# A change to a kernel

A Trainium2 kernel in raw Bass. Each change is traced through the code before it is run; then its result is given, and at the end why.

## The inputs

From the reference program:

~~~python
D_MODEL = 1024
BATCH = 1
SEQ = 512
DEPTH = 2
GRID_W = 64
EPS = 1e-6
Q_BLOCK = 128
ROPE_THETA = 10000.0
NEG_INF = -1e30
N_GROUPS = 4
GROUP_WIDTH = D_MODEL // N_GROUPS
MIX_WIDTH = N_GROUPS * GROUP_WIDTH
D_FF = 256 * ((8 * D_MODEL // 3 + 255) // 256)
NA_HEAD_DIM = 64
NA_HEADS = GROUP_WIDTH // NA_HEAD_DIM
NA_KH = 8
NA_KW = 16
MLA_HEADS = 4
MLA_V = GROUP_WIDTH // MLA_HEADS
MLA_NOPE = 64
MLA_ROPE = 32
MLA_Q_RANK = D_MODEL // 4
MLA_KV_RANK = D_MODEL // 8
DIFF_HEADS = 4
DIFF_V = GROUP_WIDTH // DIFF_HEADS
DIFF_QK = DIFF_V // 2
GQA_HEADS = 4
GQA_KV_HEADS = 2
GQA_DIM = GROUP_WIDTH // GQA_HEADS
T5_BUCKETS = 32
T5_MAX_DIST = 128
A_IN = 3 * NA_HEADS * NA_HEAD_DIM
B_IN = MLA_Q_RANK + MLA_KV_RANK + MLA_ROPE
C_IN = 3 * DIFF_HEADS * DIFF_V
D_IN = (GQA_HEADS + 2 * GQA_KV_HEADS) * GQA_DIM
IN_WIDTH = A_IN + B_IN + C_IN + D_IN
IN_SPLITS = [A_IN, A_IN + B_IN, A_IN + B_IN + C_IN]
DEPTH_2 = 1
D_MIX = D_MODEL
D_GROUP = D_MIX // 4
HEAD_DIM = 64
def setup_inputs(seed=0):
    out = dict(first_inputs(seed))
    for name, value in second_inputs(seed + 1).items():
        if name != "x":
            out[name + "_2"] = value
    return out
def setup_inputs(seed=0):
    import zlib
    import numpy as np
    out = dict(_drawn_inputs(seed))
    spreads = {}
    factors = {'na_q_norm': 2.801,
     'na_k_norm': 3.006,
     'mla_q_lat_norm': 3.06,
     'mla_q_norm': 3.273,
     'mla_k_norm': 2.911,
     'diff_q_norm': 3.804,
     'diff_k_norm': 3.815,
     'gqa_q_norm': 3.039,
     'b_forget_2': 46.28,
     'rwkv_w2_2': 8.0,
     'rwkv_a0_2': 4.501,
     'rwkv_a2_2': 4.441,
     'rwkv_ln_g_2': 5.867,
     'rwkv_ln_b_2': 8.0,
     'lru_conv_b_2': 4.053,
     'lru_b_a_2': 64.0,
     'lru_b_x_2': 50.524}
    for name, (base, spread) in spreads.items():
        noise = np.random.default_rng([zlib.crc32(name.encode()), seed]).standard_normal(out[name].shape)
        drawn = base * np.exp(spread * noise) if base else spread * noise
        out[name] = jnp.asarray(drawn.astype(out[name].dtype))
    for name, factor in factors.items():
        out[name] = (out[name] * factor).astype(out[name].dtype)
    return out
~~~

## The kernel

This version passes the check below. Parts that the changes do not touch are left out, as marked.

~~~python
from contextlib import ExitStack
import numpy as np
import concourse.bass as bass
from concourse import mybir
F32 = mybir.dt.float32
F32R = mybir.dt.float32r
ALU = mybir.AluOpType
ACT = mybir.ActivationFunctionType
AX = mybir.AxisListType
P = 128
D = 1024
S = 512
# ... lines 13 to 18 left out
KD = D // P
KF = F // P
T = S // P
HEADS = 4
HD = G // HEADS
NA_KH, NA_KW = 8, 16
NOPE, ROPE = 64, 32
QKD = NOPE + ROPE
# ... lines 27 to 51 left out
assert KH % 2 and KD % 2 == 0
COLS = {}
for _name, _n in (("mix_norm", KD), ("ffn2_norm", KD), ("final_norm", KD), ("na_q_norm", 1),
                  ("na_k_norm", 1), ("mla_q_lat_norm", 2), ("mla_kv_lat_norm", 1), ("diff_q_norm", 1),
                  ("diff_k_norm", 1), ("diff_subln", 1), ("na_beta", 2), ("mla_beta", 2), ("gqa_beta", 2)):
    COLS[_name] = sum(n for _, n in COLS.values()), _n
N_COLS = sum(n for _, n in COLS.values())
ROWS = {}
for _name, _n in (("mla_q_norm", QKD), ("mla_k_norm", QKD), ("gqa_q_norm", HD), ("gqa_k_norm", HD),
                  ("diff_lambda", 4 * DQK), ("lambda_init", 1), ("one_less_init", 1)):
    ROWS[_name] = sum(n for _, n in ROWS.values()), _n
N_ROWS = sum(n for _, n in ROWS.values())
SEGS = [(NA_QK, 0, 8, HD), (C_Q, 8, 1, Q_RANK), (C_Q + Q_RANK, 9, 1, KV_RANK), (DF_QK, 10, 16, DQK),
        (GQ_QK, 26, 6, HD)]
N_SEG = 32
T5_W = S + S - P
NA_M = 2 * NA_KH - 2
def attention_units():
    units = []
    for mixer in ("na", "diff", "gqa", "mla"):
        for h in range(HEADS):
            for i in range(T):
                units += [(mixer, h, i)] if mixer != "diff" else [(mixer, 2 * h, i), (mixer, 2 * h + 1, i)]
    return units
UNITS = attention_units()
N_U = len(UNITS)
OUTPUTS = [u for u, x in enumerate(UNITS) if x[0] != "diff" or x[1] % 2]
N_OUT = len(OUTPUTS)
PAIRS = [u for u in OUTPUTS if UNITS[u][0] == "diff"]
assert PAIRS[0] % 2 == 1
MIXERS = ["na", "diff", "gqa", "mla"]
MIX_AT = {"na": 0, "mla": 1, "diff": 2, "gqa": 3}
MIX_END = {m: max(u for u, x in enumerate(UNITS) if x[0] == m) for m in MIXERS}
GN_SUM, GN_ROOT, GN_SCALE, GN_TURN, GN_COPY = 0, T, T + 1, T + 3, T + 4
# ... lines 86 to 106 stand in the diff
    kinds = [TURN_FREED.get(k, "y") for k, _, _ in TURNS[0:n + 1]]
    return kinds[n], kinds.count(kinds[n])
RW_LORA = 32
CONV_W = 4
LRU_C = 8.0
GN_EPS = 64e-5
FORGET = 4 * G
SB_AT = FORGET + HEADS
RW_AT = SB_AT + 4 * G
LORA_AT = RW_AT + 3 * G
RG_AT = LORA_AT + 2 * RW_LORA
LX_AT = RG_AT + G
LG_AT = LX_AT + G
IN2_W = LG_AT + G
IN2_PANELS = ([[(a * G, G)] for a in range(4)] + [[(SB_AT + a * G, G)] for a in range(4)] +
              [[(RW_AT + a * G, G)] for a in range(3)] + [[(LORA_AT, 2 * RW_LORA), (FORGET, P - 2 * RW_LORA)]] +
              [[(a, G)] for a in (RG_AT, LX_AT, LG_AT)])
PAN2_OUT = len(IN2_PANELS)
TOK_V, TOK_FG, TOK_SV, TOK_SG, TOK_RG = (j * G for j in range(5))
FQ_T, FK_T, SQ_T, SK_T, LX_T, LG_T = 10, 12, 14, 16, 18, 20
# ... lines 127 to 129 left out
IN2_STEPS = [(n, kind, at, t) for n, (kind, at) in enumerate(IN2_KINDS)
             for t in range({"tok": T, "lora": 1}.get(kind, 2))]
N_IN2 = len(IN2_STEPS)
IN2_TOK = [m for m, x in enumerate(IN2_STEPS) if x[1] == "tok"]
IN2_FEAT = [m for m, x in enumerate(IN2_STEPS) if x[1] != "tok"]
COLS2 = {}
for _name, _n in (("final_g_2", KD), ("rwkv_mu_2", 7), ("rwkv_w0_2", 2), ("rwkv_a0_2", 2),
                  ("rwkv_k_k_2", 2), ("rwkv_k_a_2", 2), ("rwkv_r_k_2", 2), ("lru_conv_w_2", 2 * CONV_W),
                  ("lru_conv_b_2", 2), ("lru_b_a_2", 2), ("lru_b_x_2", 2), ("lru_lambda_2", 2), ("b_forget_2", 1)):
    COLS2[_name] = sum(n for _, n in COLS2.values()), _n
N_COLS2 = sum(n for _, n in COLS2.values())
# ... lines 141 to 143 left out
assert 1 << LEVELS == CHUNK
SMALL = {}
for _name, _n in (("levels", LEVELS * P), ("strict_T", P), ("incl_T", P), ("causal_add", P), ("strict_add", P),
                  ("strict_mul", P), ("head_ones", P), ("head_sel", 2 * HEADS), ("chunk_keep", S),
                  ("ln_g", G), ("ln_b", G), ("lora_w", G), ("w_a", P), ("w_x", P)):
    SMALL[_name] = sum(n for _, n in SMALL.values()), _n
N_SMALL_CONST = SMALL["ln_g"][0]
assert sum(SMALL["w_x"]) <= HEADS * NA_M * GRID_W
# ... lines 152 to 158 left out
assert BESIDE["features"] < N_FOX + 2
def at_layer(l, per_layer, n):
    return l * per_layer + n
def build_program(nc, A, out):
    ctx = ExitStack()
    with ctx:
        place = [(nc.sbuf_base + 63) // 64 * 64]
        def sb(name, shape, dtype=F32, at=None):
            size = 4 * int(np.prod(shape[1:]))
            if at is None:
                at = place[0]
                place[0] += (size + 31) // 32 * 32
            return nc.alloc_sbuf_tensor_at(name, shape, dtype, offset=at)
# ... lines 172 to 178 left out
        spare = sb("spare", [P, 4, S], F32, h_lo_at + 4 * (KD - 4) * S)
# ... lines 180 to 218 left out
        assert (NA_T * S >= 4 * PAN) and NA_T + 4 == KF
# ... lines 220 to 225 left out
        def squares_row(g, t):
            return spare[:, t, :] if g == "gqa" else (probs if t < 2 else probsT)[:, t % 2, :]
# ... lines 228 to 234 left out
        def mix_gain(mixer, j):
            return col("diff_subln") if mixer == "diff" else col(mixer + "_beta", j)
# ... lines 237 to 432 left out
        def lat_weights():
            uq = raw[:, PAN_LAT % 2, 0:2 * HEADS * QKD].rearrange("p (k n) -> p k n", k=2)
            return uq, raw[:, PAN_LAT % 2, 2 * HEADS * QKD:2 * HEADS * QKD + HEADS * P]
# ... lines 436 to 445 left out
        def _(sp):
# ... lines 447 to 453 left out
            def load_gate_up(l, f, i, tile, more=0):
                take(l, i, more)
                for j, w in enumerate((w_gate[f], w_up[f])):
# ... lines 457 to 464 left out
            def load_columns(l, i, w, pieces):
                take(l, i)
                n = sum(m for _, m in pieces)
# ... lines 468 to 475 left out
            def load_ffn(l, f):
                for half in range(2):
                    first = ffn_first(f, half)
                    with sp.Fori(0, KH // 2) as i:
                        for c in range(2):
                            load_gate_up(l, f, first + c, i * 2 + half * KH + c, i)
                    load_gate_up(l, f, first + KH - 1, half * KH + KH - 1)
                    with sp.Fori(0, KD // 2) as i:
                        for c in range(2):
                            load_down(l, f, first + KH + c, half, i * 2 + c, i)
            with sp.Fori(0, DEPTH) as l:
                load_ffn(l, 1)
                for n, piece in enumerate(IN_CHUNKS):
# ... lines 489 to 498 left out
            for n, pieces in enumerate(IN2_PANELS):
# ... lines 500 to 517 left out
        def _(pool):
# ... lines 519 to 545 left out
        def _(pe):
# ... lines 547 to 568 left out
            def product(to, left, right, n, ready=None):
                for k in range(n):
                    if ready is not None:
# ... lines 572 to 595 left out
            def ffn(l, f):
                c = 0 if f == 1 else 2
                n_norm = at_layer(l, 4, c)
                for half in range(2):
                    first, g = ffn_first(f, half), hid_at(l, f, half)
                    if half == 0:
                        gate_up(l, first, 0, g, ready=operand(l, c))
                        root_sums(n_norm)
                    with pe.Fori(0, KH // 2) as i:
                        for c in range(2):
                            j = c + 1 - half
                            gate_up(l, first + j, j % 2, g + i * 2 + j, i)
                    if half == 1:
                        gate_up(l, first + KH - 1, 0, g + KH - 1)
                    d = down_at(l, f, half)
                    with pe.Fori(0, KD // 2) as i:
                        for c in range(2):
                            down(l, first + KH + c, c, d + i * 2 + c, g + KH, i)
            def project(l):
                for n, (a, w) in enumerate(IN_CHUNKS):
                    i = PAN_IN + n
                    for t in range(T):
                        if n == NA_TURN_PANEL + t // 2:
                            turn(l, t)
# ... lines 620 to 628 left out
            def turn(l, n):
                kind, t, _ = TURNS[n]
                if n >= 2:
                    freed, count = turns_freed(n - 2)
                    pe.wait_ge({"turn": turn_copied, "up": up_copied, "y": y_split}[freed],
                               at_layer(l, {"turn": N_TP, "up": 2 * T, "y": 2 * len(MIXERS)}[freed], count))
                b = bank[MISC + n % 2]
                if kind == "up":
                    latents_up(l, b, *divmod(t, 2)).then_inc(turned, 1)
                    return
                if kind in GROUPS:
                    order = list(GROUPS).index(kind)
                    pe.wait_ge(prepared, at_layer(l, (len(GROUPS) + 2) * T, order * T + t + 1))
                    a, m = GROUPS[kind][0][0], {"lat": 3, "gqa": 3}.get(kind, 4)
                    parts = [proj[:, t, a + j * P:a + (j + 1) * P] for j in range(m)]
                elif kind == "mla":
                    pe.wait_ge(prepared, at_layer(l, (len(GROUPS) + 2) * T, len(GROUPS) * T + t + 1))
                    a = (MQ_AT, MK_AT)[t % 2]
                    parts = [proj[:, t // 2, a + h * QKD:a + (h + 1) * QKD] for h in range(HEADS)]
                else:
                    mixer = MIXERS.index(kind[2:])
                    pe.wait_ge(gn_scaled, at_layer(l, len(MIXERS), mixer + 1))
                    parts = [mixed[:, mixer % 2, i, t * P:(t + 1) * P] for i in range(T)]
                for j, part in enumerate(parts):
                    last = pe.transpose(b[0:part.shape[1], j * P:(j + 1) * P], part, ident[:, :])
                last.then_inc(turned, 1)
            def latents_up(l, b, t, j):
                if t == 0 and j == 0:
                    pe.wait_ge(raw_loaded[PAN_LAT % 2], (used(l, PAN_LAT) + 1) * 32)
                    pe.wait_ge(turn_copied, at_layer(l, N_TP, turns_freed(turn_at("lat", T - 1))[1]))
# ... lines 659 to 661 left out
                for k in range(2):
                    last = pe.matmul(b[:, 0:HEADS * QKD], lat_T[:, k, t * P:(t + 1) * P], uq[:, k, :],
                                     start=(k == 0), stop=(k == 1))
                return last
            def operands(mixer, h, i):
                cut = slice(i * P, (i + 1) * P)
                if mixer == "na":
                    q, k, b, n = NA_T + h // 2, NA_T + 2 + h // 2, h % 2 * HD, HD
                elif mixer == "diff":
                    q, k, b, n = DF_T + h // 4, DF_T + 2 + h // 4, h % 4 * DQK, DQK
                elif mixer == "gqa":
                    q, k, b, n = GQ_T + h % 2, GQ_T + 2, h // 2 * HD, HD
                else:
                    q, k, b, n = ML_T + h, ML_T + HEADS + h, 0, QKD
                return qk_T[b:b + n, q, cut], qk_T[b:b + n, k, :]
            def values(mixer, h, t):
                a = {"na": NA_V + h * HD, "diff": DF_V + h // 2 * HD, "gqa": GQ_V + h // 2 * HD,
                     "mla": KV_AT + h * P + NOPE}[mixer]
                return proj[:, t, a:a + HD]
            def attention(l):
                pe.wait_ge(proj_copied, at_layer(l, N_PROJ, N_PROJ))
                for step in range(N_U + GN_COPY):
                    u = step
                    if u < N_U:
# ... lines 686 to 688 left out
                        if u == 0 or UNITS[u - 1][0] != mixer:
                            last = turn_at(mixer, 2 * T - 1 if mixer == "mla" else T - 1)
                            pe.wait_ge(turn_copied, at_layer(l, N_TP, turns_freed(last)[1]))
                        q, k = operands(*UNITS[u])
                        pe.matmul(bank[SCORE + u % 2][:, :], q, k, start=True, stop=True).then_inc(scores_done, 1)
                    if step - 2 in OUTPUTS:
                        u, v = step - 2, OUTPUTS.index(step - 2)
                        if u in PAIRS:
                            pe.wait_ge(pair_ready, at_layer(l, len(PAIRS), PAIRS.index(u) + 1))
                        elif u >= N_U - 2:
                            pe.wait_ge(probs_ready, at_layer(l, N_U, u + 1))
                        if v >= 2:
                            pe.wait_ge(probsT_ready, at_layer(l, N_OUT, v - 1))
                        for t in range(T):
                            last = pe.transpose(bank[TURNED + v % 2][:, t * P:(t + 1) * P],
                                                probs[:, u % 2, t * P:(t + 1) * P], ident[:, :])
                        last.then_inc(probs_turned, 1)
                    if step - 3 in OUTPUTS:
                        v = OUTPUTS.index(step - 3)
                        pe.wait_ge(probsT_ready, at_layer(l, N_OUT, v + 1))
                        if v >= 2:
                            pe.wait_ge(mix_taken, at_layer(l, N_OUT, v - 1))
                        mixer, h, i = UNITS[step - 3]
                        for t in range(T):
# ... lines 713 to 721 stand in the diff
                    split(l, first + c)
                    for j in range(PW // P):
                        d = c * (PW // P) + j
                        if d >= 4:
                            pe.wait_ge(added, count + d - 3)
                        product(bank[d % 4][:, :], w_parts(first + c, KD, PW, slice(j * P, (j + 1) * P)), h_parts(), KD)\
                            .then_inc(done, 1)
            with pe.Fori(0, DEPTH) as l:
                ffn(l, 1)
                project(l)
                attention(l)
                project_out(l, PAN_OUT, at_layer(l, 2 * len(MIXERS), 2 * len(MIXERS)), out_done, out_added,
                            at_layer(l, KD, 0))
                ffn(l, 2)
                root_sums(at_layer(l, 4, 3))
            def project2():
                for m, (n, kind, at, t) in enumerate(IN2_STEPS):
                    if t == 0:
                        split(DEPTH, n)
# ... lines 741 to 746 left out
                    if kind == "tok":
                        last = product(bank[m % 4][:, 0:G], h_parts(slice(t * P, (t + 1) * P)),
                                       w_parts(n, KD, G, slice(None)), KD, ready)
                    else:
                        last = product(bank[m % 4][:, :], w_parts(n, KD, P if kind == "lora" else G,
# ... lines 752 to 755 left out
            def turn_tokens(n, parts):
# ... lines 757 to 761 left out
                for j, part in enumerate(parts):
                    last = pe.transpose(bank[MISC + n % 2][:, j * P:(j + 1) * P], part, ident[:, :])
                last.then_inc(turn2, 1)
            def lru_gate_products(ct):
# ... lines 766 to 769 left out
                for g, name in enumerate(("w_a", "w_x")):
# ... lines 771 to 888 left out
            def rwkv_chunks():
                pe.wait_ge(tok_copied, 1)
                for c in range(T):
# ... lines 892 to 894 left out
                    for par in range(2):
                        rows_ = slice(par * HD, (par + 1) * HD)
                        for b, right in ((par, rw_alpha), (2 + par, rw_rho)):
                            for j, left in enumerate((rw_beta, rw_kappa)):
# ... lines 899 to 962 left out
                    for q in range(HEADS):
# ... lines 964 to 968 left out
                        for half in range(2):
                            rows_ = slice(half * HD, (half + 1) * HD)
                            t0 = c * P + half * HD
                            pe.matmul(bank[2 + par][rows_, pair * HD:(pair + 1) * HD],
                                      rw_rho[feat, pair, t0:t0 + HD],
# ... lines 974 to 1002 left out
        def _(act):
# ... lines 1004 to 1006 left out
            def norm_in(n, first=None):
                act.wait_ge(x_ready, n + 1)
                for k in range(KD):
                    if first is not None:
                        act.wait_ge(gain_ready, first + k + 1)
# ... lines 1012 to 1023 left out
            def gate_up(l, g, b, at):
                act.wait_ge(gate_scaled, g + 1)
                act.activation(silu[:, b, :], silu[:, b, :], ACT.Silu).then_inc(silu_ready, 1)
            def hid_part(g, b, at):
                act.wait_ge(hid_whole, g + 1)
                act.copy(hid_hi_flat[:, at], hid_full[:, b, :]).then_inc(hid_hi_ready, 1)
            hid_hi_flat = hid_hi[:, :, :].rearrange("p k s -> p (k s)")
            def ffn(l, f, after):
                c = 0 if f == 1 else 2
                n_norm = at_layer(l, 4, c)
                for half in range(2):
                    first, g = ffn_first(f, half), hid_at(l, f, half)
                    if half == 0:
                        norm_root(n_norm)
                    def tile(j, i, next_):
                        at = bass.ds(i * (2 * S) + j * S, S) if i is not None else slice(j * S, (j + 1) * S)
                        turn_ = 0 if i is None else i * 2
                        more = 0 if i is None else i
                        gate_up(l, g + turn_ + j, j % 2, at)
                        split(l, first + j + 2, next_, more)
                        hid_part(g + turn_ + j, j % 2, at)
# ... lines 1045 to 1051 left out
                    with act.Fori(0, KD // 2 - 1) as i:
                        for c in range(2):
                            act.wait_ge(down_done, d + i * 2 + c + 1)
                            split(l, first + KH + c + 2, KH * P, i)
                    for c in range(2):
# ... lines 1057 to 1059 left out
                        elif after is not None:
                            split(l, after + c, PAN)
            def project(l):
                norm_root(at_layer(l, 4, 1))
                act.drain()
                for n, (a, w) in enumerate(IN_CHUNKS):
# ... lines 1066 to 1080 left out
            def out_splits(l, first, done, count, after):
                for c in range(D // PW + 2):
                    if c >= 2:
                        act.wait_ge(done, count + (c - 1) * (PW // P))
                    if c < D // PW:
                        split(l, first + c, PAN)
                    elif after is not None:
# ... lines 1088 to 1100 left out
            def turn_copy(l, n):
                kind, t, _ = TURNS[n]
                act.wait_ge(turned, at_layer(l, N_TURNED, n + 1))
                whole = bank[MISC + n % 2]
                if kind == "up":
                    a, w = ((MQ_AT, HEADS * QKD), (KV_AT, HEADS * P))[t % 2]
# ... lines 1107 to 1110 left out
                if kind == "lat":
# ... lines 1112 to 1114 left out
                elif kind == "gqa":
                    last = act.copy(qk_T[:, GQ_T:GQ_T + 3, cut], b[:, 0:3, :])
                elif kind == "mla":
                    o = ML_T + HEADS * (t % 2)
                    last = act.copy(qk_T[0:QKD, o:o + HEADS, t // 2 * P:(t // 2 + 1) * P], b[0:QKD])
                else:
                    o = NA_T if kind == "na" else DF_T
                    act.activation(qk_T[:, o:o + 2, cut], b[:, 0:2, :], ACT.Copy, scale=col(kind + "_q_norm"))
                    last = act.activation(qk_T[:, o + 2:o + 4, cut], b[:, 2:4, :], ACT.Copy, scale=col(kind + "_k_norm"))
                last.then_inc(turn_copied, 1)
            def attention(l):
                act.wait_ge(lam_dots, at_layer(l, 1, 1))
                act.activation(lam[:, 0:2], lam[:, 0:2], ACT.Exp).then_inc(lam_exps, 1)
                for step in range(N_U + GN_COPY + 1):
                    for n, mixer in enumerate(MIXERS):
                        if step == MIX_END[mixer] + GN_COPY:
                            for j in range(2):
                                m = turn_at("y " + mixer, j)
                                act.wait_ge(turned, at_layer(l, N_TURNED, m + 1))
                                act.activation(h_hi[:, 2 * MIX_AT[mixer] + j, :], bank[MISC + m % 2][:, :], ACT.Copy,
                                               scale=mix_gain(mixer, j)).then_inc(y_hi_ready, 1)
                    if step - 2 in OUTPUTS:
                        v = OUTPUTS.index(step - 2)
                        act.wait_ge(probs_turned, at_layer(l, N_OUT, v + 1))
                        if v >= 2:
                            act.wait_ge(mix_done, at_layer(l, N_OUT, v - 1))
                        act.copy(probsT[:, v % 2, :], bank[TURNED + v % 2][:, :]).then_inc(probsT_ready, 1)
                    u = step
                    if u < N_U:
                        mixer = UNITS[u][0]
                        act.wait_ge(max_ready, at_layer(l, N_U, u + 1))
# ... lines 1146 to 1157 stand in the diff
                        inverse_root(lat_rs[:, :, :], lat_ms[:, :, :]).then_inc(lat_root, 1)
                    for n, mixer in enumerate(MIXERS):
                        if step == MIX_END[mixer] + GN_ROOT:
                            act.wait_ge(gn_mean, at_layer(l, len(MIXERS), n + 1))
                            inverse_root(gn_rs[:, :, :], gn_ms[:, :, :]).then_inc(gn_root, 1)
            with act.Fori(0, DEPTH) as l:
                for c in range(2):
                    split(l, c, PAN)
                norm_in(at_layer(l, 4, 0), operand(l, 0))
                ffn(l, 1, PAN_IN)
                act.wait_ge(layer_loaded, at_layer(l, 48, 48))
                norm_in(at_layer(l, 4, 1), operand(l, 1))
                project(l)
                attention(l)
                act.wait_ge(mix_done, at_layer(l, N_OUT, N_OUT))
                out_splits(l, PAN_OUT, out_done, at_layer(l, KD, 0), PAN_FFN2)
                norm_in(at_layer(l, 4, 2), operand(l, 2))
                ffn(l, 2, None)
                norm_in(at_layer(l, 4, 3))
                norm_root(at_layer(l, 4, 3))
            def in2_width(n):
                return KD * sum(w for _, w in IN2_PANELS[n])
            def project2():
                norm_root(4 * DEPTH)
                act.drain()
                for m, (n, kind, at, t) in enumerate(IN2_STEPS):
                    act.wait_ge(in2_done, m + 1)
                    if kind == "tok":
                        act.activation(tok2[:, t, at:at + G], bank[m % 4][:, 0:G], ACT.Copy, scale=rstd_tok[:, t:t + 1])\
# ... lines 1187 to 1313 left out
            def rwkv():
                for t in range(T):
                    for j, (x, y) in enumerate(((v_tok, alpha_tok), (beta_tok, kappa_tok))):
# ... lines 1317 to 1355 left out
        def _(dve):
# ... lines 1357 to 1371 left out
            def norm_in(first, gain=None):
                def whole(k):
                    if k >= 2:
                        dve.wait_ge(h_ready, first + k - 1)
# ... lines 1376 to 1378 left out
                for k in range(KD):
                    if k + 1 < KD:
                        whole(k + 1)
                    dve.wait_ge(h_hi_ready, first + k + 1)
# ... lines 1383 to 1404 left out
            def hidden(l, g, b, at, next_):
# ... lines 1406 to 1413 left out
                dve.tensor_tensor(hid_lo_flat[:, at], hid_full[:, b, :], hid_hi_flat[:, at].bitcast(F32), ALU.subtract)\
                    .then_inc(hid_ready, 1)
            def ffn(l, f, after):
# ... lines 1417 to 1419 left out
                for half in range(2):
                    first, g = ffn_first(f, half), hid_at(l, f, half)
                    if half == 0:
                        norm_root(n_norm)
                    def tile(j, i, next_):
                        at = bass.ds(i * (2 * S) + j * S, S) if i is not None else slice(j * S, (j + 1) * S)
                        turn_ = 0 if i is None else i * 2
                        more = 0 if i is None else i
                        hidden(l, g + turn_ + j, j % 2, at, lambda: split(l, first + j + 2, next_, more))
# ... lines 1429 to 1435 left out
                    def add(c, i):
                        turn_ = KD - 2 if i is None else i * 2
                        dve.wait_ge(down_done, d + turn_ + c + 1)
                        x = x_flat[:, bass.ds(i * (2 * S) + c * S, S)] if i is not None else xT[:, KD - 2 + c, :]
                        dve.scalar_tensor_tensor(x, bank[MIXED + c][:, :], 0.5, x, ALU.mult, ALU.add).then_inc(down_added, 1)
                    with dve.Fori(0, KD // 2 - 1) as i:
                        for c in range(2):
                            add(c, i)
                            split(l, first + KH + c + 2, KH * P, i)
                    for c in range(2):
                        add(c, None)
                        if half == 0:
                            split(l, ffn_first(f, 1) + c, PAN)
                        elif after is not None:
                            split(l, after + c, PAN)
                dve.drain()
                dve.nop().then_inc(x_ready, 1)
            def mean_square(ms, width):
                return dve.tensor_scalar(ms, ms, 1.0 / width, EPS, ALU.mult, ALU.add)
            def spread(v, n):
                return v.unsqueeze(2).to_broadcast([P, v.shape[1], n])
            def across(v, n):
                return v.unsqueeze(1).to_broadcast([P, n, v.shape[1]])
            def rotate(x, heads, cos, sin, half, parts):
                v = x.rearrange("p h (r a d) -> p h r a d", r=parts, a=2)
                n = heads * parts * 2 * half
                for r in range(parts):
                    xr = v[:, :, r]
                    o = r * 2 * half
                    c = cos[:, o:o + 2 * half].rearrange("p (a d) -> p a d", a=2)
                    s = sin[:, o:o + 2 * half].rearrange("p (a d) -> p a d", a=2)
                    m = heads * 2 * half
                    t0 = spare[:, 2 * r, 0:m].rearrange("p (h a d) -> p h a d", h=heads, a=2)
                    t1 = spare[:, 2 * r + 1, 0:m].rearrange("p (h a d) -> p h a d", h=heads, a=2)
                    dve.tensor_tensor(t0, xr, c.unsqueeze(1).to_broadcast([P, heads, 2, half]), ALU.mult)
                    dve.tensor_tensor(t1, xr[:, :, ::-1, :], s.unsqueeze(1).to_broadcast([P, heads, 2, half]), ALU.mult)
                dve.drain()
                for r in range(parts):
                    m = heads * 2 * half
                    t0 = spare[:, 2 * r, 0:m].rearrange("p (h a d) -> p h a d", h=heads, a=2)
                    t1 = spare[:, 2 * r + 1, 0:m].rearrange("p (h a d) -> p h a d", h=heads, a=2)
                    if parts == 1:
                        last = dve.tensor_tensor(v[:, :, r], t0, t1, ALU.add)
                        continue
                    w = 2 * half
                    f0, f1 = (spare[:, 2 * r + b, 0:m].rearrange("p (h w) -> p h w", h=heads) for b in range(2))
                    for g in range(2):
                        dve.tensor_tensor(x[:, g:4:2, r * w:(r + 1) * w], f0[:, 2 * g:2 * g + 2], f1[:, 2 * g:2 * g + 2],
                                          ALU.add)
                    last = dve.tensor_tensor(x[:, 4:6, r * w:(r + 1) * w], f0[:, 4:6], f1[:, 4:6], ALU.add)
                return last
            ROPE_AT = {"mla": (0, ROPE), "gqa": (2 * ROPE, 2 * ROPE + HD)}
            def seg_sums(l, g, ts=range(T)):
                order = list(GROUPS).index(g)
                for t in ts:
                    dve.wait_ge(seg_sq, at_layer(l, len(GROUPS) * T, order * T + t + 1))
                    for a, s0, n, w in GROUPS[g]:
                        o = a - GROUPS[g][0][0]
                        last = dve.tensor_reduce(seg_ms[:, t, s0:s0 + n], squares_row(g, t)[:, o:o + n * w]
                                                 .rearrange("p (n w) -> p n w", n=n), AX.X, ALU.add)
                    last.then_inc(seg_summed, 1)
                if T - 1 not in ts:
                    return
                dve.drain()
                for a, s0, n, w in GROUPS[g]:
                    last = mean_square(seg_ms[:, :, s0:s0 + n], w)
                last.then_inc(seg_mean, 1)
            def seg_scale(l, g, t):
                for a, s0, n, w in GROUPS[g]:
                    x = proj[:, t, a:a + n * w].rearrange("p (n w) -> p n w", n=n)
                    last = dve.tensor_tensor(x, x, spread(seg_rs[:, t, s0:s0 + n], w), ALU.mult)
                if g == "gqa":
                    dve.drain()
                    dve.tensor_tensor(x[:, 0:4], x[:, 0:4], across(row("gqa_q_norm"), 4), ALU.mult)
                    dve.tensor_tensor(x[:, 4:6], x[:, 4:6], across(row("gqa_k_norm"), 2), ALU.mult)
                    dve.drain()
                    c, s = ROPE_AT["gqa"]
                    last = rotate(x, 6, rope[:, t, c:c + HD], rope[:, t, s:s + HD], HD // 4, 2)
                last.then_inc(prepared, 1)
            def project(l):
                for n in range(len(IN_CHUNKS)):
                    if n + 2 < len(IN_CHUNKS):
                        split(l, PAN_IN + n + 2, KD * IN_CHUNKS[n + 2][1])
                    for g in GROUPS:
                        order = list(GROUPS).index(g)
                        if n == GROUP_PANEL[g] + 1:
                            dve.wait_ge(seg_root, at_layer(l, len(GROUPS), order + 1))
                            for t in range(T):
                                seg_scale(l, g, t)
                        if n == GROUP_PANEL[g] and g != "gqa":
                            seg_sums(l, g)
                lp = row("diff_lambda").rearrange("p (a d) -> p a d", a=4)
                for j in range(2):
                    dve.tensor_tensor(junk[:, j * DQK:(j + 1) * DQK], lp[:, 2 * j, :], lp[:, 2 * j + 1, :], ALU.mult)
                dve.drain()
                dve.tensor_reduce(lam[:, 0:2], junk[:, 0:2 * DQK].rearrange("p (a d) -> p a d", a=2), AX.X, ALU.add)\
                    .then_inc(lam_dots, 1)
                dve.tensor_scalar(col("diff_subln"), col("diff_subln"), row("one_less_init"), None, ALU.mult)
            def mla_heads(t):
                return [proj[:, t, a:a + HEADS * QKD].rearrange("p (h w) -> p h w", h=HEADS) for a in (MQ_AT, MK_AT)]
            def mla_squares(l, t):
                dve.wait_ge(up_copied, at_layer(l, 2 * T, 2 * t + 2))
                kv = proj[:, t, KV_AT:KV_AT + HEADS * P].rearrange("p (h w) -> p h w", h=HEADS)
                q, k = mla_heads(t)
                dve.tensor_copy(k[:, :, 0:NOPE], kv[:, :, 0:NOPE])
                dve.tensor_copy(k[:, :, NOPE:QKD], across(proj[:, t, K_ROPE:K_ROPE + ROPE], HEADS))
                dve.drain()
                for j, x in enumerate((q, k)):
                    dve.tensor_tensor(mla_square(j), x, x, ALU.mult)
                dve.drain()
            def mla_square(j):
                return spare[:, j, 0:HEADS * QKD].rearrange("p (h w) -> p h w", h=HEADS)
            def mla_sums(t):
                for j in range(2):
                    dve.tensor_reduce(lat_ms[:, t, HEADS * j:HEADS * (j + 1)], mla_square(j), AX.X, ALU.add)
                if t == T - 1:
                    dve.drain()
                    mean_square(lat_ms[:, :, :], QKD).then_inc(lat_mean, 1)
            def mla_scale(l, t, j):
                if t == 0 and j == 0:
                    dve.wait_ge(lat_root, at_layer(l, 1, 1))
                x, gain = mla_heads(t)[j], ("mla_q_norm", "mla_k_norm")[j]
                dve.tensor_tensor(x, x, spread(lat_rs[:, t, HEADS * j:HEADS * (j + 1)], QKD), ALU.mult)
                dve.drain()
                dve.tensor_tensor(x, x, across(row(gain), HEADS), ALU.mult)
                dve.drain()
                c, s = ROPE_AT["mla"]
                rotate(x[:, :, NOPE:QKD], HEADS, rope[:, t, c:c + ROPE], rope[:, t, s:s + ROPE], ROPE // 2, 1)
# ... lines 1564 to 1584 stand in the diff
                if mixer == "na":
                    a = (NA_KH - 2 - 2 * i) * GRID_W
                    return na_bias[:, h, a:a + S]
                if mixer == "diff":
                    a = S - P - i * P
                    return t5_bias[:, h // 2, a:a + S]
                return None
            def pair(l, u):
                first = (u - 1) % 4
                dve.wait_ge(probs_ready, at_layer(l, N_U, u + 1))
                dve.reciprocal(share[:, first:first + 2], total[:, first:first + 2])
                dve.drain()
                dve.tensor_scalar(ratio[:, :], share[:, first + 1:first + 2], total[:, first:first + 1], lam[:, 3:4],
                                  ALU.mult, ALU.mult)
                dve.drain()
                p = probs[:, u % 2, :]
                dve.scalar_tensor_tensor(p, p, ratio[:, :], probs[:, (u - 1) % 2, :], ALU.mult, ALU.add)\
                    .then_inc(pair_ready, 1)
            def attention(l):
                dve.wait_ge(bias_ready, at_layer(l, 1, 1))
# ... lines 1605 to 1609 left out
                for step in range(N_U + GN_COPY + 1):
                    for n, mixer in enumerate(MIXERS):
                        if step == MIX_END[mixer] + GN_COPY:
# ... lines 1613 to 1621 left out
                    if u < N_U:
# ... lines 1623 to 1626 left out
                        if b is not None:
# ... lines 1628 to 1633 left out
                    if step - 3 in OUTPUTS:
                        u, v = step - 3, OUTPUTS.index(step - 3)
                        mixer, h, i = UNITS[u]
                        at = (u - 1 if u in PAIRS else u) % 4
                        if u not in PAIRS:
                            dve.reciprocal(share[:, at:at + 1], total[:, at:at + 1])
                            dve.drain()
                        dve.wait_ge(mix_done, at_layer(l, N_OUT, v + 1))
                        h = h // 2 if mixer == "diff" else h
                        dve.tensor_scalar(mixed[:, MIXERS.index(mixer) % 2, i, h * HD:(h + 1) * HD],
                                          bank[MIXED + v % 2][:, 0:HD], share[:, at:at + 1], None, ALU.mult)\
                            .then_inc(mix_taken, 1)
                    prepare(l, step)
                    for n, mixer in enumerate(MIXERS):
                        parts = HEADS if mixer == "diff" else 1
                        w = G // parts
                        i = step - MIX_END[mixer] - GN_SUM
# ... lines 1651 to 1663 left out
                        if step == MIX_END[mixer] + GN_SCALE:
                            dve.wait_ge(gn_root, at_layer(l, len(MIXERS), n + 1))
                        i = 2 * (step - MIX_END[mixer] - GN_SCALE)
# ... lines 1667 to 1672 left out
            def project_out(l, first, done, added, count, after):
                for c in range(2):
                    split(l, first + c, PAN)
                for c in range(D // PW):
# ... lines 1677 to 1680 left out
                    if c + 2 < D // PW:
                        split(l, first + c + 2, PAN)
                    elif after is not None:
# ... lines 1684 to 1699 left out
            def project2():
                for m, (n, kind, at, t) in enumerate(IN2_STEPS):
                    b = bank[m % 4]
                    if kind != "tok":
                        dve.wait_ge(in2_done, m + 1)
                    if kind == "feat":
                        scale = HD ** -0.5 if at in (FQ_T, SQ_T) else 1.0
                        last = dve.scalar_tensor_tensor(feat2[:, at + t, :], b[:, :], scale, rstd, ALU.mult, ALU.mult)
                    elif kind == "rw":
                        last = dve.tensor_tensor(rw_raw[:, at + t, :], b[:, :], rstd, ALU.mult)
                    elif kind == "lora":
                        n_ = 2 * RW_LORA
                        dve.tensor_tensor(rw_raw[0:n_, at, :], b[0:n_, :], rstd[0:n_, :], ALU.mult)
                        last = dve.tensor_tensor(forget, b[n_:n_ + HEADS, :], rstd[n_:n_ + HEADS, :], ALU.mult)
                    if kind != "tok":
                        last.then_inc(in2_feat, 1)
                    if (m + 1 == N_IN2 or IN2_STEPS[m + 1][0] != n) and n + 2 < len(IN2_PANELS):
                        split(DEPTH, n + 2, KD * sum(w for _, w in IN2_PANELS[n + 2]))
# ... lines 1718 to 1875 left out
            def gate(y, at, n):
                dve.drain()
                dve.wait_ge(gates_ready, n + 1)
                dve.tensor_tensor(y, y, tok2[:, :, at:at + G], ALU.mult).then_inc(gated, 1)
            def stick():
                for step in range(N_FOX + 3):
                    u = step
                    if u < N_FOX:
# ... lines 1884 to 1886 left out
                        keep, rest, log = sb_keep[:, u % 2, :], sb_rest[:, u % 2, :], sb_log[:, u % 2, :]
# ... lines 1888 to 1894 left out
                        dve.tensor_tensor_scan(rest[:, 0:n][:, ::-1], ones_wide[:, 0:n], keep[:, 0:n][:, ::-1], 0.0,
                                               ALU.mult, ALU.add)
                        dve.drain()
                        dve.tensor_tensor(rest[:, 0:n], z, rest[:, 0:n], ALU.subtract)
                        dve.drain()
                        dve.tensor_tensor(rest[:, cut], rest[:, cut], small("strict_add"), ALU.add).then_inc(sb_logit, 1)
# ... lines 1901 to 2001 left out
            for c in range(2):
                split(DEPTH, c, KD * sum(w for _, w in IN2_PANELS[c]))
# ... lines 2004 to 2024 left out
def qk_scale(mixer):
    return float({"na": HD, "diff": DQK, "gqa": HD, "mla": QKD}[mixer]) ** -0.5
def unit_scale(mixer):
    return 1.0 if mixer in ("na", "diff") else qk_scale(mixer)
# ... lines 2029 to 2061 left out
def lay_out(inputs):
    a = {k: np.asarray(v) for k, v in inputs.items()}
# ... lines 2064 to 2069 left out
    arrays["cols"] = np.ascontiguousarray(np.concatenate([columns(a[k], n) for k, (_, n) in COLS.items()], 2))
# ... lines 2071 to 2075 left out
    arrays["rows"] = np.ascontiguousarray(np.concatenate([given.get(k, a.get(k)) for k in ROWS], 1))
# ... lines 2077 to 2080 left out
    for odd in range(2):
        for m in range(NA_M):
            rel[:, odd, :, :, m, :] = rpb[:, :, m + 1 - odd, :][:, :, dc].transpose(0, 2, 1, 3)
# ... lines 2084 to 2090 left out
    arrays["cols2"] = np.ascontiguousarray(np.concatenate([columns2(k, n) for k, (_, n) in COLS2.items()], 1))
# ... lines 2092 to 2096 left out
def kernel(**inputs):
# ... lines 2098 to 2100 left out
    arrays = {f"in_{k}": v for k, v in lay_out(inputs).items()}
    A = {k[3:]: nc.dram_tensor(k, v.shape, mybir.dt.from_np(v.dtype), kind="ExternalInput").ap()
         for k, v in arrays.items()}
    out = nc.dram_tensor("out_0", (1, S, D), F32, kind="ExternalOutput").ap()
# ... lines 2105 to 2107 left out
~~~

## The check

Each version is built for the chip and then run in the instruction-level simulator with its race detector on. The run must end, and the outputs must be finite and agree with the reference within bounds. A version can fail by a data race, a semaphore race, a deadlock, NaN or inf, wrong values, a read of memory that it has not written, or a refusal by the build. The simulator fills memory that was never written with NaN and refuses most reads of bytes that still belong to an earlier tile.

## Change 1, to the kernel above

~~~diff
--- before.py
+++ after.py
@@ -86,21 +86,33 @@
 GROUPS = {"na": SEGS[0:1], "lat": SEGS[1:3], "diff": SEGS[3:4], "gqa": SEGS[4:5]}
 GROUP_PANEL = {g: (x[-1][0] + x[-1][2] * x[-1][3] - 1) // PW for g, x in GROUPS.items()}
 NA_TURN_PANEL = GROUP_PANEL["na"] + 4
-GQ_SUM, GQ_ROOT, GQ_SCALE, GQ_TURN = 2, T + 2, T + 3, T + 5
-UP = GQ_TURN + T
-ML_SUM = UP + 3
-ML_ROOT = ML_SUM + 2 * T
+EVERY = 2
+GQ_SUM = 1
+GQ_ROOT = GQ_SUM + EVERY * (T - 1) + 1
+GQ_SCALE = GQ_ROOT + 1
+GQ_TURN = GQ_SCALE + EVERY * T
+UP = GQ_TURN + EVERY * T
+UP_END = UP + EVERY * 2 * T
+ML_SUM = UP + EVERY + 2
+ML_ROOT = ML_SUM + 2 * EVERY * (T - 1) + 2
 ML_SCALE = ML_ROOT + 1
-ML_TURN = max(ML_SCALE, MIX_END["na"] + GN_TURN) + 2
-TURNS = ([("na", t, None) for t in range(T)] + [("lat", t, t) for t in range(T)] +
-         [("diff", t, T + t) for t in range(T)] + [("gqa", t, GQ_TURN + t) for t in range(T)] +
-         [("up", m, UP + m) for m in range(2 * T)] + [("mla", m, ML_TURN + m) for m in range(2 * T)] +
+ML_TURN = ML_SCALE + EVERY + 1
+TURNS = ([("na", t, None) for t in range(T)] + [("lat", t, EVERY * t) for t in range(T)] +
+         [("diff", t, EVERY * (T + t)) for t in range(T)] + [("gqa", t, GQ_TURN + EVERY * t) for t in range(T)] +
+         [("up", m, UP + EVERY * m) for m in range(2 * T)] + [("mla", m, ML_TURN + EVERY * m) for m in range(2 * T)] +
          [("y " + m, j, MIX_END[m] + GN_TURN) for m in MIXERS for j in range(2)])
 TURNS.sort(key=lambda x: -1 if x[2] is None else x[2])
 N_TURNED = len(TURNS)
 TURN_FREED = {"up": "up", "na": "turn", "lat": "turn", "diff": "turn", "gqa": "turn", "mla": "turn"}
 N_TP = sum(TURN_FREED.get(k) == "turn" for k, _, _ in TURNS)
-assert ML_TURN + 2 * T < MIX_END["gqa"] and GQ_TURN + T < MIX_END["diff"]
+TURNS_BY_STEP = {}
+for _n, (_, _, _at) in enumerate(TURNS):
+    TURNS_BY_STEP.setdefault(_at, []).append(_n)
+assert ML_TURN + EVERY * (2 * T - 1) + 1 <= MIX_END["gqa"] and EVERY * (2 * T - 1) + 1 <= MIX_END["na"]
+assert all(len({TURNS[n][0] for n in x}) == 1 for at, x in TURNS_BY_STEP.items() if at is not None)
+def nth(step, first, every, n):
+    k, rest = divmod(step - first, every)
+    return k if rest == 0 and 0 <= k < n else None
 def turn_at(kind, j):
     return [x[0:2] for x in TURNS].index((kind, j))
 def turns_freed(n):
@@ -713,9 +725,8 @@
                             last = pe.matmul(bank[MIXED + v % 2][:, 0:HD], probsT[:, v % 2, t * P:(t + 1) * P],
                                              values(mixer, h, t), start=(t == 0), stop=(t == T - 1))
                         last.then_inc(mix_done, 1)
-                    for n, (_, _, at) in enumerate(TURNS):
-                        if at == step:
-                            turn(l, n)
+                    for n in TURNS_BY_STEP.get(step, []):
+                        turn(l, n)
             def project_out(l, first, split_all, done, added, count):
                 pe.wait_ge(y_split, split_all)
                 for c in range(D // PW):
@@ -1146,12 +1157,12 @@
                         act.activation(probs[:, u % 2, :], bank[SCORE + u % 2][:, :], ACT.Exp,
                                        bias=top[:, u % 2, 1:2], scale=unit_scale(mixer),
                                        accum_out=total[:, u % 4:u % 4 + 1]).then_inc(probs_ready, 1)
-                    for n, (kind, _, at) in enumerate(TURNS):
-                        if at == step - 1 and kind in TURN_FREED:
+                    for n in TURNS_BY_STEP.get(step - 1, []):
+                        if TURNS[n][0] in TURN_FREED:
                             turn_copy(l, n)
                     if step == GQ_ROOT:
                         seg_roots(l, "gqa")
-                    if step == UP + 2 * T:
+                    if step == UP_END:
                         act.nop().then_inc(hi_ready[PAN_LAT % 2], 1)
                     if step == ML_ROOT:
                         act.wait_ge(lat_mean, at_layer(l, 1, 1))
@@ -1564,21 +1575,24 @@
                 dve.drain()
                 dve.nop().then_inc(prepared, 1)
             def prepare(l, step):
-                if 0 <= step - GQ_SUM < T:
-                    seg_sums(l, "gqa", [step - GQ_SUM])
+                t = nth(step, GQ_SUM, EVERY, T)
+                if t is not None:
+                    seg_sums(l, "gqa", [t])
                 if step == GQ_SCALE:
                     dve.wait_ge(seg_root, at_layer(l, len(GROUPS), len(GROUPS)))
-                if 0 <= step - GQ_SCALE < T:
-                    seg_scale(l, "gqa", step - GQ_SCALE)
-                if 0 <= step - ML_SUM < 2 * T:
-                    t, odd = divmod(step - ML_SUM, 2)
-                    if odd:
-                        mla_sums(t)
-                    else:
-                        mla_squares(l, t)
-                if 0 <= step - ML_SCALE < 2 * T:
-                    mla_scale(l, *divmod(step - ML_SCALE, 2))
-                if step == UP + 2 * T + 1:
+                t = nth(step, GQ_SCALE, EVERY, T)
+                if t is not None:
+                    seg_scale(l, "gqa", t)
+                t = nth(step, ML_SUM, 2 * EVERY, T)
+                if t is not None:
+                    mla_squares(l, t)
+                t = nth(step, ML_SUM + 1, 2 * EVERY, T)
+                if t is not None:
+                    mla_sums(t)
+                m = nth(step, ML_SCALE, EVERY, 2 * T)
+                if m is not None:
+                    mla_scale(l, *divmod(m, 2))
+                if step == UP_END + 1:
                     dve.wait_ge(hi_ready[PAN_LAT % 2], used(l, PAN_LAT) + 1)
                     dve.nop().then_inc(split_ready[PAN_LAT % 2], 1)
             def bias_of(mixer, h, i):
~~~

### Trace

1. Hunks in order.
 a. Constants: `EVERY = 2`, new `GQ_*`, `UP`, `UP_END`, `ML_*`; new steps in `TURNS`, hence a new order over banks `MISC + n % 2` and behind the counts of `turned`, and turns that wait for other counts of `turn_copied`, `up_copied`, `y_split`; `TURNS_BY_STEP`, `nth`, new asserts.
 b. PE: turns are taken from `TURNS_BY_STEP.get(step, [])`.
 c. ACT: copies come from `TURNS_BY_STEP.get(step - 1, [])`; the `hi_ready[PAN_LAT % 2]` increment moves to `UP_END`.
 d. DVE `prepare`: `nth` decides the steps of `seg_sums`, `seg_scale`, `mla_squares`, `mla_sums`, `mla_scale`; the `split_ready` increment moves to `UP_END + 1`. Buffers: `proj`, `spare`, `seg_ms`, `lat_ms`, `lat_rs`.

2. Numbers. T = 4 and HEADS = 4. Units: na 0-15, diff 16-47, gqa 48-63, mla 64-79. `MIX_END` is 15, 47, 63, 79. GN_ROOT 4, GN_SCALE 5, GN_TURN 7, GN_COPY 8.
 Before: GQ_SCALE 7, UP 13, ML_SUM 16, ML_ROOT 24, ML_SCALE 25, ML_TURN 27.
 After: GQ_ROOT = 1+6+1 = 8, GQ_SCALE 9, GQ_TURN 17, UP 25, UP_END 41, ML_SUM 29, ML_ROOT = 29+12+2 = 43, ML_SCALE 44, ML_TURN 47.
 Asserts: 47+14+1 = 62 <= 63, and 15 <= 15. The steps of y turns are 22, 54, 70, 86. The others near them are odd (gqa 17-23, up 25-39, mla 47-61), so no step mixes kinds. The build-time asserts hold.

3. Turn order: na 0-3; lat 4-7 at steps 0, 2, 4, 6; diff 8-11 at 8-14; gqa 12-14 at 17, 19, 21; y na 15, 16 at 22; gqa 17 at 23; up 18-25 at 25-39; mla 26-29 at 47-53; y diff 30, 31 at 54; mla 32-35 at 55-61; y gqa 36, 37 at 70; y mla 38, 39 at 86.

4. Can a bank wait close a cycle? Turn 16 (PE step 22) needs turn 14 copied; ACT copies it in step 22 after the exp of unit 22, whose scores PE issued earlier in step 22. Turn 17 (step 23) needs `y_split` 1; DVE does that at the top of step 23 after ACT's `y_hi_ready` at the top of step 23, which needs `turned` from PE step 22. Turn 31 (step 54) needs turn 29, copied in ACT step 54. Turn 32 (step 55) needs `y_split` 3, from the top of DVE step 55. Each edge points to work already issued, so there is no cycle.

5. Does each consumer come after its operand? Diff unit 16 needs turn 11 (step 14, copied in ACT step 15). Gqa unit 48 needs a turn made at 23. Mla unit 64 needs turn 35 (step 61, copied in 62). `turns_freed(last)[1]` supplies the matching count, and ACT copies in turn order.

6. GQA chain: sums at 1, 3, 5, 7; `seg_mean` after t = 3; ACT roots at 8; DVE waits for `seg_root` at 9; scales at 9, 11, 13, 15. These increment `prepared` 13-16, and gqa turns begin at 17. The squares in `spare[:, t, :]` are read by step 7, before `rotate` writes `spare` at 9. Consistent.

7. MLA front: up m at 25+2m is copied in ACT at 26+2m. `mla_squares(t)` at 29+4t waits for `up_copied` 2t+2, whose copy is at ACT step 28+4t. `mla_sums(t)` follows at 30+4t, the last at 42, and `lat_mean` is set then. ACT takes the root at 43 and DVE waits at 44. The `hi_ready` nop at 41 comes after the last up copy at 40, and DVE waits for it at 42. This holds.

8. Scales: `nth(step, 44, 2, 8)` gives m = 0 at 44, 3 at 50, 5 at 54, 6 at 56, 7 at 58; turns at 47+2m follow. Ordering holds, but do these late steps share scratch with something now live? `mla_scale` calls `rotate(..., ROPE // 2, 1)`, which writes `t0 = spare[:, 2 * r, 0:m]` and `t1 = spare[:, 2 * r + 1, 0:m]` with r = 0 and m = 4*32 = 128: `spare[:, 0, 0:128]` and `spare[:, 1, 0:128]`.

9. Where does `spare` lie? `spare = sb("spare", [P, 4, S], F32, h_lo_at + 4 * (KD - 4) * S)` with KD = 8 starts 4*4*512 = 8192 bytes into `h_lo`, which is row 4 of the low parts. So spare rows 0-3 are `h_lo` rows 4-7.

10. Who owns `h_lo` rows 4 and 5 during attention? ACT writes the high part of y in `h_hi[:, 2 * MIX_AT[mixer] + j, :]`; `MIX_AT["diff"]` = 2 gives rows 4 and 5. The DVE low part follows at `step == MIX_END[mixer] + GN_COPY`, for diff step 47+8 = 55. Its body (lines 1613-1621) is left out; but `y_split` frees the MISC bank, and `project_out` multiplies `h_parts()` after waiting for all 8 splits, so the low part of row 2*MIX_AT+j must be in `h_lo` by then.

11. Middle trip on DVE. The top of step 55 writes `h_lo` rows 4 and 5 for diff. Step 56 calls `mla_scale(l, 3, 0)`, whose rotate writes x*cos and x*sin into columns 0:128 of those rows. Step 58, `mla_scale(l, 3, 1)`, writes them again with k's products. Nothing rewrites diff's low parts: later splits are gqa (rows 6, 7 at step 71) and mla (rows 2, 3 at step 87). Before the change the last `mla_scale` was at step 32, before 55, so the overlay was dead scratch by then.

12. How large is the damage? The low part should be the small residue left after the fp32r high part. It now holds normalised, gained rope products of order one, for 128 tokens and two of the eight feature rows. The PE multiplies `h_lo` by the output weights and the DVE adds the products into `xT` in each of two layers, and attention mixes later tokens further. The values are finite, and the error is far above a rounding residue.

13. Would it be reported as a race first? Both writers are on DVE, and `mla_scale` holds several `dve.drain()` between the split at 55 and the rotate at 56. PE reads `h_lo` only after `pe.wait_ge(y_split, split_all)`, whose last increment (step 87) is behind the rotate in DVE order. Everything is ordered, and the bytes are written, so neither a race nor an unwritten read arises.

14. Other overlays: gqa's y low parts (rows 6, 7) come at 71, after `spare`'s last use at 58; na's rows 0, 1 lie outside `spare`. The placement of `lat_T` and of the GN scratch is in left-out lines, so nothing is claimed of them.

15. Weighing: the semaphore schedule closes everywhere traced, and the asserts guard turn steps, not scratch life. One fault is certain on every schedule: rotate at steps 56 and 58 overwrites diff's low parts stored at step 55. The forecast is finite but wrong output. The remaining doubt is the unseen body of the y split.

Verdict before the run: it gives wrong values (chance of passing: 5 in 100).

### Result

The version read memory that it had not written, or went out of bounds.

~~~text
RuntimeError: Attempt to read data for sbuf tensor h_lo_51 (id: 8) accessed memory that's potentially conflicting with
  - spare_52 (line 183, 
~~~

## Trying a fix

Step 11 found this: the message's `h_lo_51` read conflicts with `spare_52`, because rotations at 56 and 58 follow the low-part store at 55; the message is cut at "line 183". Every MLA scale must precede 55. Starting gqa turns earlier moves the chain while retaining `EVERY`.

~~~diff
--- before.py
+++ after.py
@@ -91,5 +91,5 @@
 GQ_ROOT = GQ_SUM + EVERY * (T - 1) + 1
 GQ_SCALE = GQ_ROOT + 1
-GQ_TURN = GQ_SCALE + EVERY * T
+GQ_TURN = GQ_SCALE + EVERY
 UP = GQ_TURN + EVERY * T
 UP_END = UP + EVERY * 2 * T
@@ -110,4 +110,5 @@
     TURNS_BY_STEP.setdefault(_at, []).append(_n)
 assert ML_TURN + EVERY * (2 * T - 1) + 1 <= MIX_END["gqa"] and EVERY * (2 * T - 1) + 1 <= MIX_END["na"]
+assert ML_SCALE + EVERY * (2 * T - 1) < MIX_END["diff"] + GN_COPY
 assert all(len({TURNS[n][0] for n in x}) == 1 for at, x in TURNS_BY_STEP.items() if at is not None)
 def nth(step, first, every, n):
~~~

Gqa turns fall at 11 to 17, up turns at 19 to 33, MLA sums end at 36, scales run 38 to 52 and turns 41 to 55. The last rotation precedes the low-part store at 55. Gqa turns now interleave with diff turns, and y na with up turns, but no step mixes kinds and each freed count refers to earlier work. Left-out scratch uses are the remaining risk. Chance of passing: 88 in 100.

The patched version passed the check.

The pass confirms that ending the MLA scales at 52 cures the fault; the patched version was not run on a chip. The patch gives up the wait of gqa turns until all four gqa scales are issued, and keeps the stride. "Every MLA scale must precede 55" holds only while `rotate` uses `spare` rows 0 and 1: moving it to rows 2 and 3, whose `h_lo` rows are stored at 71, is another possible mend; left-out lines may use those rows. The added assert was not tested alone.

## Why change 1 failed

The deciding rule is one live owner per byte. It follows from the explicit offset that lays `spare` over `h_lo`; the refusal is the message's.

The only protection before the change was the schedule: the last `mla_scale` ran at 25 + 7 = 32, and no printed assert tied it to the store. A chip has the same addresses, so the sums would be wrong (not run).

The trace in hindsight. Steps 8 to 11 reached the real cause, and the passing run bears them out.

The false step is 13: "the bytes are written, so neither a race nor an unwritten read arises". It tested only for bytes never written and for missing order. The check also refuses most reads of bytes that belong to another tile, and `h_lo` and `spare` are separate allocations over one range. The `spare` declaration with its explicit offset, beside a last write through `spare` and a next read through `h_lo`, showed before the run that the refusal comes at the read, ahead of any comparison of outputs.

Step 15 then carried the wrong class into the forecast. Step 12's estimate of finite wrong sums describes what a chip would compute, but the simulator does not get that far. The trace named no second fault, and the patched version showed none.

To carry over. When a schedule change delays a use of scratch overlaid on another tensor, compare its last write with the first store into the host tensor's same rows. If the scratch writes last, expect this simulator to refuse most reads of those rows through the host tensor, a matmul's among them, before any values are compared.
